# A change to a kernel

A Trainium2 kernel in Tile. Each change is traced through the code before it is run; then its result is given, and at the end why.

## The inputs

From the reference program:

~~~python
D_MODEL = 1024
BATCH = 1
SEQ = 2048
DEPTH = 1
D_INNER = D_MODEL
HEAD_DIM = 64
N_HEADS = D_INNER // HEAD_DIM
N_MIXERS = 2
GRID_W = 64
NA_ROWS = 8
NA_COLS = 16
NA_QBLOCK = 16
NA_KBLOCK = NA_QBLOCK + NA_COLS
DIL_PAIRS = ((128, 1), (512, 4), (2048, 16))
N_DIL_GROUPS = len(DIL_PAIRS)
RMS_EPS = 1e-6
NEG_INF = -1e30
kernel_name = "hybrid_natten_dilated_encoder"
_drawn_inputs = setup_inputs
def setup_inputs(seed: int = 0) -> dict:
    key = jax.random.key(seed)
    ks = jax.random.split(key, 10)
    f32 = jnp.float32
    n_in_a = 4 * D_INNER
    n_in_b = (3 * N_DIL_GROUPS + 1) * D_INNER
    return {
        "x": jax.random.normal(ks[0], (BATCH, SEQ, D_MODEL), f32),
        "norm_0": 1.0 + 0.02 * jax.random.normal(ks[1], (D_MODEL,), f32),
        "w_in_0": jax.random.normal(ks[2], (D_MODEL, n_in_a), f32) * D_MODEL ** -0.5,
        "rpb_0": 0.02 * jax.random.normal(ks[3], (N_HEADS, 2 * NA_ROWS - 1, 2 * NA_COLS - 1), f32),
        "w_out_0": jax.random.normal(ks[4], (D_INNER, D_MODEL), f32) * D_INNER ** -0.5,
        "norm_1": 1.0 + 0.02 * jax.random.normal(ks[5], (D_MODEL,), f32),
        "w_in_1": jax.random.normal(ks[6], (D_MODEL, n_in_b), f32) * D_MODEL ** -0.5,
        "w_out_1": jax.random.normal(ks[7], (D_INNER, D_MODEL), f32) * D_INNER ** -0.5,
        "norm_f": 1.0 + 0.02 * jax.random.normal(ks[8], (D_MODEL,), f32),
    }
def setup_inputs(seed=0):
    import zlib
    import numpy as np
    out = dict(_drawn_inputs(seed))
    spreads = {}
    factors = {'norm_0': 8.0, 'rpb_0': 24.106, 'norm_f': 8.985}
    for name, (base, spread) in spreads.items():
        noise = np.random.default_rng([zlib.crc32(name.encode()), seed]).standard_normal(out[name].shape)
        drawn = base * np.exp(spread * noise) if base else spread * noise
        out[name] = __import__('jax').numpy.asarray(drawn.astype(out[name].dtype))
    for name, factor in factors.items():
        out[name] = (out[name] * factor).astype(out[name].dtype)
    return out
~~~

## The kernel

This version passes the check below. Parts that the changes do not touch are left out, as marked.

~~~python
from contextlib import ExitStack
import numpy as np
import concourse.bass as bass
import concourse.tile as tile
from concourse import mybir
from concourse._compat import with_exitstack
from concourse.masks import make_identity
F32 = mybir.dt.float32
F32R = mybir.dt.float32r
BF16 = mybir.dt.bfloat16
I32 = mybir.dt.int32
AF = mybir.ActivationFunctionType
OP = mybir.AluOpType
PSUM = bass.MemoryType.PSUM
DRAM = bass.MemoryType.DRAM
S, D, H, HD = 2048, 1024, 16, 64
ROWS, GW, KH, KW = 32, 64, 8, 16
NK = D // 128
NU = 4 * D // 256
NP = H // 2
RPB_ROWS, RPB_W = 26, 32
EPS = 1e-6
ROOT = (0.703952253, 2.38924456)
ROOT_K = 2 * (2 * ROOT[0]) ** 2
# ... lines 25 to 30 stand in the diff
COL_TYPE = [0, 1, 1, 2]
TYPE_ROWS = [(0, 11), (-4, 11), (-4, 8)]
TYPE_COLS = [(0, 24), (-8, 24), (-8, 16)]
MASK_N = [[(u1 - u0) * (v1 - v0) for v0, v1 in TYPE_COLS] for u0, u1 in TYPE_ROWS]
MASK_ALL = sum(sum(n) for n in MASK_N[:2])
LAST_ALL = sum(MASK_N[2])
KINDS = {"q": 0, "k": 4, "v": 8, "g": 12}
def mask_table():
    out = []
    for t, (u0, u1) in enumerate(TYPE_ROWS):
        T = (0, 1, 3)[t]
        for c, (v0, v1) in enumerate(TYPE_COLS):
            C = (0, 1, 3)[c]
            half, qr, col, strip, kr, kc = np.ogrid[:2, T * 8:T * 8 + 8, :8, :(v1 - v0) // 8, T * 8 + u0:T * 8 + u1, :8]
            qc = C * 16 + half * 8 + col
# ... lines 46 to 49 left out
            out.append(np.where(ok, 0.0, NEG).astype(np.float32).reshape(128, -1))
    return np.concatenate(out, axis=1)
def strips(C):
    out = []
    for s in range(KEY_COLS[C][0] // 8, KEY_COLS[C][1] // 8):
        halves = [h for h in range(2) if abs(2 * C + h - s) <= 1]
        out.append((s, s - KEY_COLS[C][0] // 8, halves[0] * 64, len(halves) * 64))
    return out
@with_exitstack
def build(ctx, tc, x, xr, xt, wg, rpb, last, w_out, n0, nf, masks, out):
    nc = tc.nc
    ctx.enter_context(tc.manual_schedule())
    dram = ctx.enter_context(tc.tile_pool(name="dram", bufs=1, space=DRAM))
    qd = [dram.tile([128, S], F32, name=f"qd{p}") for p in range(NP)]
    kd = [dram.tile([128, S], F32, name=f"kd{p}") for p in range(NP)]
    sgd = [dram.tile([128, S], F32, name=f"sgd{p}") for p in range(NP)]
    vd = [dram.tile([4, S, 128], F32, name=f"vd{u}") for u in range(2)]
    ogd = [dram.tile([128, 4, NP, 128], F32, name=f"ogd{T}") for T in range(4)]
# ... lines 68 to 72 left out
    wp = pool("wp", 8)
    raw = pool("raw", 6)
    kp = pool("kp", 2)
    qp = pool("qp", 2)
    vp = pool("vp", 2)
    vhalf = []
    def vh(shape, dt, nm):
        if not vhalf:
            t = vp([128, 1024], dt, nm)
            vhalf.extend((t[:, :512], t[:, 512:]))
        return vhalf.pop(0)
    sp = pool("sp", 2)
    xp = pool("xp", 8)
    mkp = pool("mkp", 1)
    pt = pool("pt", 1)
    mp = pool("mp", 10)
    ep = pool("ep", 2)
    def sixths():
        t = pt([128, 3072], F32R, "sixths")
        return [t[:, i * 512:i * 512 + 512] for i in range(6)]
    lp = pool("lp", 1)
    ev = pool("ev", 8)
    rbp = pool("rbp", 3)
    tiny = ctx.enter_context(tc.tile_pool(name="tiny", bufs=6))
    banks = ctx.enter_context(tc.tile_pool(name="banks", bufs=8, space=PSUM))
    def bank(n, name):
        return banks.tile([128, n], F32, name=name, tag="bank")
    z = ev([128, 512], BF16, "z")
    nc.vector.memset(z, 0.0)
    zp = bank(512, "zp")
    for _ in range(8):
# ... lines 104 to 111 left out
    g0 = one.tile([128, NK], F32, name="g0")
    accs = [one.tile([128, 512], F32, name=f"acc{i}") for i in range(2)]
    nc.scalar.dma_start(g0, n0)
    def rsqrt(y, m, n):
        h = tiny.tile([128, 8], I32, name="h")[:, :n]
        a = tiny.tile([128, 8], F32, name="a")[:, :n]
        nc.vector.tensor_scalar(h, m.bitcast(I32), 1, None, op0=OP.arith_shift_right)
        nc.vector.tensor_scalar(y.bitcast(I32), h, -1, 0x5F3759DF, op0=OP.mult, op1=OP.add)
        for _ in range(3):
            nc.vector.tensor_tensor(a, y, y, OP.mult)
            nc.vector.scalar_tensor_tensor(a, a, -0.5, m, op0=OP.mult, op1=OP.mult)
            nc.vector.scalar_tensor_tensor(y, a, 1.5, y, op0=OP.add, op1=OP.mult)
    MK = []
    def load_masks():
        MK.append(mkp([128, MASK_ALL], BF16, "mk"))
# ... lines 127 to 130 left out
    woh, wol = {}, {}
    def load_item(it):
        kind, a, b = it
        t = raws[it] = raw([128, 512], F32, "raw")
        asked_at[it] = now()
        if kind == "x":
            nc.sync.dma_start(t, xt[a * 128:(a + 1) * 128, b * 512:(b + 1) * 512])
        elif kind == "w":
            nc.sync.dma_start(t, wg[a[0], :, 512 * b:512 * b + 512])
        else:
            nc.sync.dma_start(t, w_out[a * 128:(a + 1) * 128, b * 512:(b + 1) * 512])
# ... lines 142 to 209 left out
    units_two = [(k, j) for j in range(3) for k in "kqg"]
# ... lines 211 to 218 left out
    items, seen = [], set()
# ... lines 220 to 227 left out
    clock = [0.0]
    runs = [0]
    def now():
        return clock[0] + 26 * runs[0]
# ... lines 232 to 252 left out
        for _ in range(n):
# ... lines 254 to 264 left out
        while it in items[state["used"]:]:
# ... lines 266 to 273 left out
    def store(key, lag, f):
        n = len(later)
        while n and later[n - 1][0] > clock[0] + lag:
            n -= 1
        later.insert(n, (clock[0] + lag, key, f))
    def due(n):
        clock[0] += n
        while later and later[0][0] <= clock[0]:
            later.pop(0)[2]()
    written = set()
    def must(*keys):
        assert all(k in written for k in keys), keys
        for n in range(len(later) - 1, -1, -1):
            if later[n][1] in keys:
                for _ in range(n + 1):
                    later.pop(0)[2]()
                break
# ... lines 291 to 294 left out
    def give(kind, hp, c, t, bank_=False):
        while sum(e[1][0] in "kqg" for e in later) > 1:
# ... lines 297 to 299 left out
        to, at = (lambda o: lay(kind, o), of(kind, t)) if bank_ else (lambda o: o, t)
# ... lines 301 to 332 left out
        nc.scalar.activation(v, p, AF.Copy, scale=rth[:, t:t + 1] if t < 8 else 0.5)
# ... lines 334 to 336 left out
    order7 = (1, 6, 2, 7, 5, 4, 3)
    uses = {1: ("A11", "B11"), 2: ("A12", "B21"), 3: ("S4", "B22"), 4: ("A22", "T4"),
            5: ("S1", "T1"), 6: ("S2", "T2"), 7: ("S3", "T3")}
    quarter = {"A11": 0, "A12": 1, "A21": 2, "A22": 3}
    def seven_products(us, c0, X1, also):
        seq = [(n, P) for n in range(len(us)) for P in order7]
        last = len(us) - 1
        A, F, B, U = {}, {}, {}, {}
# ... lines 345 to 350 left out
        def form(n, P):
            src = A[n, uses[P][0]]
# ... lines 353 to 360 left out
        def product(n, P):
# ... lines 362 to 366 left out
            for k in range(4):
                c = slice(k * 128, k * 128 + 128)
                for m in range(3):
                    nc.tensor.matmul(B[n, P], t[:, int(m == 2), c], x[k][int(m == 1)],
                                     start=P in (1, 6, 5) and k == 0 and m == 0, stop=k == 3 and m == 2,
                                     skip_group_check=True)
# ... lines 373 to 377 left out
        def add(n, i, P):
# ... lines 379 to 401 left out
        def run():
            then = []
            for i, (n, P) in enumerate(seq):
                product(n, P)
                kind, j = us[n]
                now, then = then, []
# ... lines 408 to 434 left out
    def load_x(c0, f, k, to, cols=slice(0, 512)):
# ... lines 436 to 447 left out
    def load_v0(u, a, b, t=None, cols=slice(0, 512), by=nc.sync):
        key = u, a, b
        if key not in VR:
# ... lines 451 to 453 left out
    def split_v(u, a, b, ks=(0, 1), by=None, fresh=True):
# ... lines 455 to 485 left out
    def stage_one():
# ... lines 487 to 489 left out
        spot = mkp([128, 3, 512], F32, "spot")
        land = {f: [p([128, n], F32, "land")[:, :512] for _ in range(4)]
                for f, p, n in (("x22", xp, 512), ("x11", vh, 512))}
        land["x12"] = [kp([128, 960], F32, "land")[:, :512] for _ in range(2)] + [xp([128, 512], F32, "land") for _ in range(2)]
        sixth = sixths()
        land["x21"] = [spot[:, k] for k in range(3)] + [lp([128, 512], F32, "land")]
        slots = [(mp, 512)] * 8 + [(sp, 512)] * 2 + sixth[:2] + [(vh, 512)] * 4
# ... lines 497 to 499 left out
        def split(f, t, k, scale=None):
# ... lines 501 to 667 left out
        def t4():
# ... lines 669 to 673 left out
        def slot(*is_):
            return lambda: [ahead(i, -1) for i in is_]
        def t1(*ks):
            return lambda: [split("T1", land["x12"][k], k, "x11") for k in ks]
        v = lambda t: lambda: evac_v(1, t, ps[t])
        tile_v(4, some("T2", "x11", 0, 1, 2, 3))
        tile_v(5, v(4), t4, slot(-9), some("T3", "x22", 0, 1))
        tile_v(6, v(5), some("T3", "x22", 2, 3), slot(-8, -7))
        tile_v(7, v(6), lambda: diagonal(0), some("T4", "x21", 0), slot(-6))
        tile_v(0, v(7), lambda: spread_rstd(0), some("T4", "x21", 1), lambda: diagonal(1))
        tile_v(1, v(0), lambda: spread_rstd(1), t1(0, 1, 2))
        tile_v(2, v(1), t1(3), some("T4", "x21", 2, 3))
# ... lines 686 to 697 left out
    def stage_two():
        x12, x11, x21 = L2["x12"], L2["x11"], L2["x21"]
        x22 = [xp([128, 512], F32, "land") for _ in range(4)]
        sixth = sixths()
        for k in range(4):
            load_x(2, "x22", k, x22[k])
        slots = {"T2": [(mp, 512)] * 8,
                 "T3": [(sp, 512)] * 2 + sixth[:5] + [(lp, 512)],
                 "T4": [(vh, 512)] * 4 + [(mp, 512)] * 2 + [sixth[5], (qp, 512)]}
        def also(n, i):
            if n == 0:
                if i == 0:
                    load_ahead()
                    load_e(0, 0, xp)[0]()
                elif i == 1:
                    load_e(0, 0, xp)[1]()
                    load_masks()
                elif i == 2:
                    for f in load_e(order[1][0], 0, homes=accs):
# ... lines 717 to 726 left out
        ahead, run = seven_products(units_two, 2, X2, also)
# ... lines 728 to 734 left out
        def block(f, x, *ks):
            def g():
                if f not in X2:
                    X2[f] = [(xs([128, 512], F32R, "h"), xs([128, 512], F32R, "l")) for _ in range(4)]
                for k in ks:
# ... lines 740 to 748 left out
        def t123(*ks):
            def g():
                for k in ks:
                    a, b, c = x11[k], x12[k], x22[k]
                    nc.vector.tensor_tensor(c, c, b, OP.subtract)
                    nc.vector.tensor_tensor(b, b, a, OP.subtract)
                    nc.vector.tensor_tensor(a, a, c, OP.add)
            return g
        def t4(*ks):
            def g():
                for k in ks:
                    nc.vector.tensor_tensor(x21[k], x21[k], x11[k], OP.subtract)
            return g
        def form(f, x, *ks):
            def g():
                for k in ks:
                    h, l = (place_of(a) for a in slots[f][2 * k:2 * k + 2])
                    X2.setdefault(f, []).append((h, l))
                    split_to(h, l, x[k], None)
            return g
        def t1(*ks):
            def g():
                for k in ks:
                    split_to(*X2["B12"][k], x12[k], None)
                X2["T1"] = X2["B12"]
            return g
        pair(0, (8, 9), both(w(0, 3), lambda: spread_rstd(3)), both(lw(1, 0), block("B12", x12, 0, 1)), block("B12", x12, 2, 3),
             block("B22", x22, 0, 1))
        pair(0, (10, 11), both(v(0, 8, 9), block("B22", x22, 2, 3)), t123(0), t123(1), lw(1, 1))
        pair(0, (12, 13), v(0, 10, 11), t123(2), t123(3), both(t4(0, 1, 2, 3), lw(1, 2)))
        pair(0, (14, 15), both(v(0, 12, 13), w(1, 0)), both(w(1, 1), lw(1, 3)), w(1, 2), w(1, 3))
        pair(1, (12,), v(0, 14, 15), form("T2", x11, 0), form("T2", x11, 1))
        pair(1, (13,), both(v(1, 12), form("T2", x11, 2)), form("T2", x11, 3))
        pair(1, (14,), both(v(1, 13), form("T3", x22, 0)), form("T3", x22, 1))
        pair(1, (15,), both(v(1, 14), lambda: ahead(-9, -1)), form("T3", x22, 2), form("T3", x22, 3))
        pair(1, (8,), both(v(1, 15), lambda: ahead(-8, -1)), t1(0), t1(1), lambda: ahead(-7, -1))
        pair(1, (9,), both(v(1, 8), t1(2)), t1(3), lambda: ahead(-6, -1), form("T4", x21, 0))
        pair(1, (10,), both(v(1, 9), form("T4", x21, 1)), form("T4", x21, 2), form("T4", x21, 3))
        pair(1, (11,), both(v(1, 10), lambda: ahead(-5)), lambda: ahead(-4), both(lambda: ahead(-3), lambda: ahead(-2)),
             both(lambda: ahead(-1), v(1, 11)))
        for k in range(4):
            hh[k, 2], hl[k, 2] = X2["B11"][k]
            hh[k, 3], hl[k, 3] = X2["B12"][k]
            hh[4 + k, 2], hl[4 + k, 2] = X2["B21"][k]
            hh[4 + k, 3], hl[4 + k, 3] = X2["B22"][k]
        run()
    def projections():
        for n, (kind, j, ph, c) in enumerate(halves):
            state["half"] = n
            w = (KINDS[kind] + j, ph)
            for a in range(2):
                if n == len(halves) - 5 and a == 0:
                    for k in range(RES_EARLY):
                        load_res(*turns_[k])
                if n == len(halves) - 1:
                    if a == 0:
                        load_og(0)
                        load_og(1)
                    else:
                        store(("og0",), 9, lambda: split_og(0))
                consume(1)
                p = yield from group(w, a, c, n)
                state["event"] = clock[0]
# ... lines 812 to 818 stand in the diff
    lastp = {T: p for p, T in order}
    def slot(T, p):
        return 7 if p == lastp[T] else p - (p > lastp[T])
    def width(C):
        return KEY_COLS[C][1] - KEY_COLS[C][0]
    def load_k(p, T):
        r0, r1 = KEY_ROWS[T]
        n = (r1 - r0) * GW
        must(*[("k", p, c) for c in range(r0 // 8, (r1 + 7) // 8)])
        def keys():
            t = kp([128, 960], F32, "kt")
# ... lines 830 to 832 left out
    def load_q(p, T):
        must(("q", p, T))
        def queries():
            QT[p, T] = qp([128, 512], F32, "q")
            nc.sync.dma_start(QT[p, T], qd[p][:, T * 512:T * 512 + 512])
        return queries
    def load_v(p, T):
        r0, r1 = KEY_ROWS[T]
        must(*[("v", p // 4, t) for t in range(r0 // 2, (r1 + 1) // 2)])
# ... lines 842 to 844 left out
    def load_sg(p, T):
        must(("g", p, T))
        SG[p, T] = sp([128, 512], F32, "sgt")
        nc.sync.dma_start(SG[p, T], sgd[p][:, T * 512:T * 512 + 512])
    def load_e(p, ty, pool_=None, homes=None):
        r0, r1 = (4, 15) if ty == 0 else (0, 15)
        def rows(s):
            t = (homes[s] if homes else (pool_ or ep)([128, 512], F32, "e"))[:, :480]
# ... lines 853 to 855 left out
    def bias(p, ty, cty):
        m0 = sum(sum(n) for n in MASK_N[:ty]) + sum(MASK_N[ty][:cty])
# ... lines 858 to 860 left out
        for s in range(2):
            t = mp([128, 512], F32, "em")[:, :n]
            EM[p, ty, cty, s] = t
            (nc.gpsimd if attending[0] or not s else nc.vector).tensor_tensor(
                sh(t), E[p, s][:, u0 + 4:u1 + 4, v0 + 8:v1 + 8].rearrange("p u (s v) -> p s u v", v=8), sh(MK[0][:, m0:m0 + n]), OP.add)
    def load_last(p):
        if p % 2:
            ts = [mp([128, 512], F32, "em") for _ in range(6)]
        else:
            m = mkp([128, 1536], F32, "em")
            e = [ep([128, 512], F32, "em") for _ in range(2)]
            ts = [m[:, :288], m[:, 288:576], m[:, 576:960], m[:, 960:1344], e[0], e[1]]
        fs = []
        at = 0
        for cty, n in enumerate(MASK_N[2]):
            for s in range(2):
                EM[p, 2, cty, s] = t = ts.pop(0)[:, :n]
                fs.append(lambda t=t, a=at, n=n, s=s: nc.sync.dma_start(t, last[2 * p + s, :, a:a + n]))
            at += n
        return fs
    X, PT, O, ST = {}, {}, {}, {}
    def scores(i, between=None):
        p, T, cs = pairs[i]
# ... lines 884 to 886 left out
        for C in cs:
            c0, c1 = KEY_COLS[C]
            qs = slice(C * 128, C * 128 + 128)
            pst = [bank((r1 - r0) * (c1 - c0), f"s{s}") for s in range(2)]
            for s in range(2):
                a = slice(s * 64, s * 64 + 64)
                nc.tensor.matmul(pst[s], qt[a, qs], kt[a, :r1 - r0, c0:c1].rearrange("p r (s c) -> p s r c", c=8), start=True, stop=True)
            got.append((C, pst))
        ST[i] = st = tiny.tile([128, 12], F32, name="st")
        for j, (C, pst) in enumerate(got):
            n = (r1 - r0) * width(C)
            X[i, C] = [xp([128, 512], F32, f"x{s}")[:, :n] for s in range(2)]
            for s in range(2):
                o = 2 * j + s
                nc.vector.tensor_tensor_reduce(X[i, C][s], pst[s], EM[p, ROW_TYPE[T], COL_TYPE[C], s], -1.0, 1e38,
                                               OP.add, OP.min, st[:, o:o + 1])
            if between and j == 0:
                between()
            for s in range(2):
                o = 2 * j + s
                nc.scalar.activation(X[i, C][s], X[i, C][s], AF.Exp, bias=st[:, o:o + 1], scale=-1.0,
                                     accum_out=st[:, 4 + o:5 + o])
    def normalise(i, both=False, between=None):
        st = ST.pop(i)
        nc.vector.reciprocal(st[:, 8:12], st[:, 4:8])
        for j, C in enumerate(pairs[i][2]):
            if j and between:
                between()
            for s in range(2):
                o = 8 + 2 * j + s
                if both and j:
                    nc.scalar.activation(X[i, C][s], X[i, C][s], AF.Copy, scale=st[:, o:o + 1])
                else:
                    nc.gpsimd.tensor_scalar(X[i, C][s], X[i, C][s], st[:, o:o + 1], 1.0, op0=OP.mult, op1=OP.mult)
    def split(C):
        return [b for b in strips(C) if b[3] == 128], [b for b in strips(C) if b[3] == 64]
    def places(m):
        p, T = order[m]
        put, at = {}, [1024, 1024]
        for C in range(4):
            full, part = split(C)
            for b, blk in enumerate(full):
# ... lines 929 to 931 left out
            for blk in part:
                for s in range(2):
                    h = blk[2] // 64
                    put[C, blk[0], s, h] = at[h]
                    at[h] += 64
        return put
    def turns(m):
        p, T = order[m]
        k = 8 * (KEY_ROWS[T][1] - KEY_ROWS[T][0])
        put = places(m)
        PT[m] = t = pt([128, 3072], F32, "pta").rearrange("p (h c) -> p h c", h=2)
        banks_ = {}
        def copy(b):
            w = (512, 512, 384)[b]
            for h in range(2):
                (nc.vector.tensor_copy if h else lambda o, i_: nc.scalar.activation(o, i_, AF.Copy))(
                    t[:k, h, b * 512:b * 512 + w], banks_[b, h][:k, :w])
        for b in range(2):
            for h in range(2):
                banks_[b, h] = bank(512, f"ph{h}")
            if b == 0:
                banks_[2, 0], banks_[2, 1] = bank(384, "ph0"), bank(384, "ph1")
            lists = [[], []]
            for C in (2 * b, 2 * b + 1):
                full, part = split(C)
                for blks in (full, part):
                    for blk in blks:
                        for s in range(2):
                            for h in range(2):
                                if (C, blk[0], s, h) in put:
                                    lists[h].append((put[C, blk[0], s, h], C, s, blk[1] * k))
            for h in range(2):
                lists[h].sort()
            for n in range(max(len(l) for l in lists)):
                for h in range(2):
                    if n < len(lists[h]):
                        o, C, s, at = lists[h][n]
                        q = slice(64 * h, 64 * h + 64)
                        nc.tensor.transpose(banks_[o // 512, h][:k, o % 512:o % 512 + 64], X[2 * m + b, C][s][q, at:at + k], ident[q, q])
# ... lines 971 to 973 left out
    def values(i):
        p, T, cs = pairs[i]
        k = 8 * (KEY_ROWS[T][1] - KEY_ROWS[T][0])
        put = places(i // 2)
        if cs[0] == 0:
            O[p, T] = bank(512, "o")
# ... lines 980 to 982 left out
        for C in cs:
            X.pop((i, C))
            full, part = split(C)
            for b, (strip, _, q0, nq) in enumerate(full + part):
                for s in range(2):
                    h = slice(q0 // 64, (q0 + nq) // 64)
                    at = put[C, strip, s, h.start]
                    to = o[s * 64:s * 64 + 64, C * 128 + q0:C * 128 + q0 + nq]
                    nc.tensor.matmul(to.rearrange("d (h q) -> d h q", q=64) if nq > 64 else to,
                                     vt[:k, strip, s * 64:s * 64 + 64], t[:k, h, at:at + 64] if nq > 64 else t[:k, h.start, at:at + 64],
                                     start=b == 0, stop=b == len(full + part) - 1, skip_group_check=True)
        if cs[1] == 3:
            del VT[p, T]
            og = ev([128, 512], F32, "og")
            nc.vector.tensor_tensor(og, o, SG.pop((p, T)), OP.mult)
            def keep():
# ... lines 999 to 1011 stand in the diff
        for j in range(2):
            nc.sync.dma_start(accs[j], bass.AP(tensor=nf.tensor, offset=nf.offset + 512 * j,
                                               ap=[[0, 128], [1, 512]]))
            store(("nf", j), 36, lambda j=j: nc.scalar.activation(accs[j], accs[j], AF.Copy, scale=float(D) ** 0.5 * NF_SCALE))
# ... lines 1016 to 1035 stand in the diff
    def split_og(n):
        t = G[n]
# ... lines 1038 to 1058 stand in the diff
                nc.vector.tensor_tensor(y[:, s], ps[:, s], xr[:, s], OP.add)
            for k, s in enumerate(cut):
                to = st[:, (j if k == 0 else 5):(j if k == 0 else 5) + 1]
                nc.scalar.activation(xr[:, s], y[:, s], AF.Square, scale=0.5 ** 0.5, accum_out=to)
            if j == 0:
                nc.vector.tensor_scalar(st[:, 6:7], st[:, 0:1], 0.5 * D * EPS, None, op0=OP.add)
# ... lines 1065 to 1071 stand in the diff
            return
        nc.vector.tensor_tensor(y, ps, xr, OP.add)
        def square():
            nc.scalar.activation(xr, y, AF.Square, scale=0.5 ** 0.5, accum_out=st[:, j:j + 1])
            squared[0] += 1
        store(("y", n, j), 5, square)
    def finish(n):
        y, st = Y[n]
        h, r, a = st[:, 2:3], st[:, 3:4], st[:, 4:5]
        def root():
# ... lines 1082 to 1087 stand in the diff
            nc.vector.tensor_scalar(r.bitcast(I32), a.bitcast(I32), -1, 0x5EDFFFF9, op0=OP.mult, op1=OP.add)
            nc.vector.scalar_tensor_tensor(a, r, h, r, op0=OP.mult, op1=OP.mult)
            nc.vector.scalar_tensor_tensor(r, a, 0.5 * ROOT[1], r, op0=OP.subtract, op1=OP.mult)
            nc.vector.scalar_tensor_tensor(a, r, h, r, op0=OP.mult, op1=OP.mult)
            nc.vector.scalar_tensor_tensor(a, a, 10 / (3 * ROOT_K), a, op0=OP.subtract, op1=OP.mult)
            nc.vector.scalar_tensor_tensor(r, a, 5 / ROOT_K ** 2, r, op0=OP.add, op1=OP.mult)
        def scale():
            if n == tiles - 1:
                nc.scalar.activation(y[0], y[0], AF.Copy, scale=r)
                nc.vector.tensor_scalar(y[1], y[1], r, None, op0=OP.mult)
            else:
                for j in range(2):
                    nc.vector.scalar_tensor_tensor(y[j], y[j], r, late["nf"][j], op0=OP.mult, op1=OP.mult)
        def send():
            for j in range(2):
                (nc.scalar if n == tiles - 1 and j == 0 else nc.sync).dma_start(
                    out[n * 128:n * 128 + 128, 512 * j:512 * j + 512], y[j])
        if ended[0]:
            store(("y", n), 12, root)
            store(("y", n), 24, scale)
            store(("y", n), 44, send)
        else:
            roots.append((clock[0] + 8, n, root, scale, send))
    roots = []
    ended = [False]
    def run_roots(most=99):
        while roots and most and (roots[0][0] <= clock[0] or ended[0]):
            most -= 1
            _, n, root, scale, send = roots.pop(0)
# ... lines 1117 to 1130 stand in the diff
        if rows_due():
            split_og(n)
            ready["split"] += 1
            return True
    def outputs():
        loaded_at = late["loaded_at"] = {0: -1e9, 1: -1e9}
        def more_rows():
            load_res(*turns_[ready["res"]])
# ... lines 1139 to 1145 stand in the diff
            if ready["res"] < min(squared[0] + RES_BUFS, k + 3, len(turns_)):
# ... lines 1147 to 1153 stand in the diff
            while n >= ready["loaded"]:
                ahead(k)
# ... lines 1156 to 1163 stand in the diff
            who = {slot(n // 4, q): q for q in range(NP)}
            for i in range(NK):
                gh, gl = G[n][i]
                q = who[i]
                while (q, j) not in woh:
                    consume(1, True)
                if k < 6 and i % 2 == 0:
                    consume(1)
                nc.tensor.matmul(p, gh, woh[q, j], start=(i == 0), stop=False)
                yield 1
                nc.tensor.matmul(p, gl, woh[q, j], start=False, stop=False)
                yield 1
                nc.tensor.matmul(p, gh, wol[q, j], start=False, stop=(i == NK - 1))
                yield 1
                ahead(k, i)
            while k >= ready["res"]:
                more_rows()
            add_rows(n, j, p)
# ... lines 1182 to 1187 stand in the diff
    first = 16
    amount[0] -= first / 2
    amount[1] += first
# ... lines 1191 to 1197 stand in the diff
    alive = [True]
    def feed(n, calm=0):
        credit[0] += n
        while credit[0] > 0 or credit[0] > -calm_debt and clock[0] - state["event"] < calm:
            if alive[0]:
                got = next(fill, None)
                if got is None:
                    alive[0] = False
                    continue
            else:
                got = next(outs, None)
                if got is None:
                    due(max(credit[0], 0.0))
# ... lines 1211 to 1213 left out
            due(got)
    def later_loads(fs, lag, step):
        for k, f in enumerate(fs):
            store(("load",), lag + k * step, f)
    def all_loads():
        while any(e[1][0] == "load" for e in later):
            later.pop(0)[2]()
    def next_sums(m):
        return next((n for n in range(m + 1, cycles) if order[n][1] < 2), None)
    def begin(m):
        all_loads()
# ... lines 1225 to 1230 stand in the diff
            nx = order[m + 1]
            later_loads([load_q(*nx), load_k(*nx)], 7, 5)
            if nx[1] == 3:
                later_loads(load_last(nx[0]), 15, 1.5)
        if m == 0:
            bias(0, 0, 2)
            tables(1, 0, 1)
    def tables(m, *ctys):
        p, T = order[m]
# ... lines 1240 to 1244 left out
    attending[0] = True
    for m in range(cycles + 1):
        a = amount[m] - 8
        begin(m)
        feed(8)
        if m:
            due_here = []
            quiet[0] = True
            if a < 12 and m > 8 and m % 2:
# ... lines 1254 to 1259 stand in the diff
                run_roots(1)
            for k in range(3):
                if m == 1 and k == 2:
                    pass
                elif a > 12 or not any(due_here) and (k < 1 or k < 2 and m > 8 and m % 2 == 0):
                    got = split_rows()
                    due_here.append(got)
                    if not got:
                        consume(1, turn=True)
                    elif a < 12 and m % 2 == 0 and len(items) - state["used"] == 8:
                        feed(a * 0.2)
                        consume(1, turn=True)
                feed(a * 0.2)
        else:
            feed(a * 0.6)
        quiet[0] = False
        feed(a * 0.4, 8 if a > 12 else 4)
        sums = next_sums(m) == m + 1
        if m:
            turns(m - 1)
            first_sums = m + 2 if m + 2 in pair_steps else m + 1 if sums and m + 1 not in pair_steps else None
            if first_sums:
                after = tiny.tile([128, 12], F32, name="st")
                nc.gpsimd.tensor_scalar(after[:88, 0:1], PT[m - 1][:88, 1, 0:1], ones[:88, 0:1], 1.0, op0=OP.mult, op1=OP.mult)
                tables(first_sums, 0, 1)
# ... lines 1285 to 1290 stand in the diff
                tables(m + 1, 2)
            if m == 0:
                feed(first)
            scores(2 * m + 1, lambda: normalise(2 * m))
            if m == 0:
                consume(2, turn=True)
        if m:
            values(2 * m - 2)
            values(2 * m - 1)
        runs[0] += 1
        for n in range(2, 24):
            if n < 8 and m == n - 2 or n == 8 and m == 5 or n in pair_steps and m == n - 3:
                for f in load_e(order[n][0], ROW_TYPE[order[n][1]], homes=accs if n >= 8 and n % 4 == 0 else None):
                    f()
        if m == 20:
            late_loads()
    ended[0] = quiet[0] = True
# ... lines 1308 to 1313 stand in the diff
    import ml_dtypes
    from concourse.bass_utils import run_bass_kernel_spmd as _run
    x = np.asarray(inputs["x"]).reshape(S, D)
    xp = x.reshape(4, 8, 8, 8, D).transpose(0, 2, 1, 3, 4).reshape(S, D)
    xc = x.reshape(ROWS, 8, 8, D).transpose(0, 2, 1, 3).reshape(S, D)
    pad = np.zeros((H, RPB_ROWS, RPB_W), np.asarray(inputs["rpb_0"]).dtype)
    pad[:, 6:6 + 2 * KH - 1, :2 * KW - 1] = np.asarray(inputs["rpb_0"])
    pad = pad.reshape(H, -1)
    spread = np.stack([pad[:, (9 - r) * RPB_W + 7 - c:][:, :480] for h in range(0, 16, 8) for r in range(8) for c in range(h, h + 8)],
# ... lines 1323 to 1325 left out
    last, at = [], MASK_ALL
    for (v0, v1), n in zip(TYPE_COLS, MASK_N[2]):
        t = spread.reshape(H, 128, 15, 32)[:, :, u0 + 4:u1 + 4, v0 + 8:v1 + 8]
        t = t.reshape(H, 128, u1 - u0, (v1 - v0) // 8, 8).transpose(0, 1, 3, 2, 4).reshape(H, 128, n)
        last.append(np.where(masks[:, at:at + n] == 0, t, np.float32(NEG)))
        at += n
    w = np.asarray(inputs["w_in_0"]).reshape(NK, 128, NU, 256).transpose(2, 1, 0, 3)
    wg = np.array([w[u] if KINDS["v"] <= u < KINDS["g"] else w[u].reshape(128, NK, 2, 128).transpose(0, 2, 1, 3).reshape(128, NK, 256)
                   for u in range(NU)]).reshape(NU, 128, 2 * D)
    arrays = {
        "x": np.ascontiguousarray(xp),
        "xr": np.ascontiguousarray(xc),
# ... lines 1338 to 1340 left out
        "last": np.ascontiguousarray(np.concatenate(last, axis=2)),
        "w_out": np.ascontiguousarray(np.asarray(inputs["w_out_0"])),
        "n0": np.ascontiguousarray(np.asarray(inputs["norm_0"]).reshape(NK, 128).T),
# ... lines 1344 to 1347 left out
    args = [nc.dram_tensor(f"in_{n}_dram", a.shape, mybir.dt.from_np(a.dtype), kind="ExternalInput").ap()
            for n, a in arrays.items()]
    args.append(nc.dram_tensor("out_0_dram", (S, D), F32, kind="ExternalOutput").ap())
    with tile.TileContext(nc) as tc:
        build(tc, *args)
    r = _run(nc, [{f"in_{n}_dram": a for n, a in arrays.items()}], core_ids=[0])
    y = r.results[0]["out_0_dram"].reshape(4, 8, 8, 8, D).transpose(0, 2, 1, 3, 4)
    return np.ascontiguousarray(y).reshape(1, S, D)
~~~

## The check

Each version is built for the chip and then run in the instruction-level simulator with its race detector on. The run must end, and the outputs must be finite and agree with the reference within bounds. A version can fail by a data race, a semaphore race, a deadlock, NaN or inf, wrong values, a read of memory that it has not written, or a refusal by the build. The simulator fills memory that was never written with NaN and refuses most reads of bytes that still belong to an earlier tile. Tile gives a tile its slot at its first write; tiles of one tag take their slots in the order in which the code first writes them, while other ready work may be reordered; a deadlock over slots is found when the kernel is built. The race detector takes semaphore waits and drains, with what follows from them, as order. Queue order serves between TensorE's matmuls and transposes, except in the row-tile case below; on another engine it does not order a compute instruction's write after an earlier compute instruction's read, whatever the distance. It also counts as data races, when nothing orders them, two engines on one PSUM bank and 32-partition quadrant, reads included; two matmuls from different row tiles of one tiling mode into one bank and quadrant; and two Pool instructions in which different Q7 cores both read or both write the same 16 partitions, the cores being counted from each operand's start partition. A wait on an engine's compute instruction covers its earlier compute instructions. Most reads of SBUF or PSUM bytes last written under another tensor's name are refused, padding included.

## Change 1, to the kernel above

~~~diff
--- before.py
+++ after.py
@@ -25,6 +25,7 @@
 NF_SCALE = -2 * ROOT[0] * 0.375 * ROOT_K ** 2
 NEG = -1e30
 RES_BUFS, RES_EARLY = 3, 1
+PLAIN = 6
 KEY_ROWS = [(0, 11), (4, 19), (12, 27), (20, 32)]
 KEY_COLS = [(0, 24), (8, 40), (24, 56), (40, 64)]
 ROW_TYPE = [0, 1, 1, 2]
@@ -812,7 +813,7 @@
                 give(kind, 2 * j + a, c, p, True)
             state["done_halves"] = n + 1
     KT, VT, QT, EM, SG, E = {}, {}, {}, {}, {}, {}
-    LAST, stored_at = {}, {}
+    stored_at = {}
     order = [(p, 0) for p in range(NP)] + [(p, T) for p in range(NP) for T in (1, 2)] + [(p, 3) for p in range(NP)]
     pairs = [(p, T, (h, h + 1)) for p, T in order for h in (0, 2)]
     N = len(pairs)
@@ -999,13 +1000,6 @@
                 nc.sync.dma_start(ogd[T][:, :, slot(T, p)], og.rearrange("p (i q) -> p i q", i=4))
                 written.add(("og", p, T))
                 stored_at[p, T] = clock[0]
-            def direct():
-                t = lp([128, 512], F32R, "last")
-                LAST[T] = h, l = t[:, :256], t[:, 256:]
-                nc.scalar.activation(h, og[:, :256], AF.Copy)
-                nc.vector.tensor_tensor(l, og[:, :256], h.bitcast(F32), OP.subtract)
-            if T == 3 and p == lastp[T]:
-                store(("last", T), 2, direct)
             store(("og", p, T), 4, keep)
     late = {}
     def late_loads():
@@ -1016,20 +1010,14 @@
         late["nf"] = accs
     RES, G, Y = {}, {}, {}
     tiles = S // 128
-    def parts(n):
-        T, i = divmod(n, 4)
-        return NK - 1 if T == 3 and i < 2 else NK
     def og_ready(n):
         T = n // 4
-        return all(("og", p, T) in written and clock[0] - stored_at[p, T] >= 12 for p in range(NP)
-                   if slot(T, p) < parts(n))
-    def whole(n):
-        return parts(n) == NK or n // 4 in LAST
+        return all(("og", p, T) in written and clock[0] - stored_at[p, T] >= 12 for p in range(NP))
     def load_og(n):
         T, i = divmod(n, 4)
-        must(*[("og", p, T) for p in range(NP) if slot(T, p) < parts(n)])
+        must(*[("og", p, T) for p in range(NP)])
         G[n] = t = wp([128, NK, 128], F32, "ograw")
-        nc.sync.dma_start(t[:, :parts(n)], ogd[T][:, i, :parts(n)])
+        nc.sync.dma_start(t, ogd[T][:, i])
     def load_res(n, j):
         RES[n, j] = rbp([128, 512], F32, "xr")
         nc.sync.dma_start(RES[n, j], x[n * 128:n * 128 + 128, 512 * j:512 * j + 512])
@@ -1038,21 +1026,18 @@
         state["event"] = clock[0]
         h, l = wp([128, NK, 128], F32R, "gh"), wp([128, NK, 128], F32R, "gl")
         for j in range(2):
-            s = slice(4 * j, min(4 * j + 4, parts(n)))
+            s = slice(4 * j, 4 * j + 4)
             nc.scalar.activation(h[:, s], t[:, s], AF.Copy)
             nc.vector.tensor_tensor(l[:, s], t[:, s], h[:, s].bitcast(F32), OP.subtract)
-        G[n] = [(h[:, i], l[:, i]) for i in range(parts(n))]
-        if parts(n) < NK:
-            q = slice(n % 4 * 128, n % 4 * 128 + 128)
-            G[n].append((LAST[n // 4][0][:, q], LAST[n // 4][1][:, q]))
+        G[n] = [(h[:, i], l[:, i]) for i in range(NK)]
     squared = [0]
     def add_rows(n, j, ps):
         xr = RES.pop((n, j))
         state["event"] = clock[0]
-        if j == 0:
-            Y[n] = [], tiny.tile([128, 8], F32, name="st3")
-        y, st = (raw if j else ev)([128, 512], F32, "y"), Y[n][1]
-        Y[n][0].append(y)
+        if n not in Y:
+            Y[n] = [None, None], tiny.tile([128, 8], F32, name="st3")
+        y, st = (raw if j and n < 3 else ev)([128, 512], F32, "y"), Y[n][1]
+        Y[n][0][j] = y
         if n == tiles - 1:
             cut = [slice(0, 256), slice(256, 512)] if j else [slice(0, 512)]
             for s in cut:
@@ -1065,7 +1050,7 @@
                 nc.scalar.activation(st[:, 7:8], st[:, 6:7], AF.Sqrt)
             else:
                 nc.vector.tensor_scalar(st[:, 7:8], st[:, 1:2], st[:, 6:7], None, op0=OP.add)
-            w = (raw if j else ev)([128, 512], F32, "yw")
+            w = ev([128, 512], F32, "yw")
             nc.vector.scalar_tensor_tensor(w, y, 0.5 ** 0.5 / NF_SCALE, late["nf"][j], op0=OP.mult, op1=OP.mult)
             Y[n][0][j] = w
             squared[0] += 1
@@ -1082,6 +1067,12 @@
             if n == tiles - 1:
                 nc.scalar.activation(h, st[:, 5:6], AF.Sqrt, bias=st[:, 7:8], scale=1.0)
                 nc.vector.reciprocal(r, h)
+                return
+            if ended[0]:
+                nc.vector.tensor_scalar(h, st[:, 0:1], st[:, 1:2], 0.5 * D * EPS, op0=OP.add, op1=OP.add)
+                nc.scalar.activation(h, h, AF.Sqrt)
+                nc.vector.reciprocal(r, h)
+                nc.vector.tensor_scalar(r, r, 0.5 ** 0.5 / NF_SCALE, None, op0=OP.mult)
                 return
             nc.vector.tensor_scalar(h, st[:, 0:1], st[:, 1:2], 0.5 * D * EPS, op0=OP.add, op1=OP.add)
             nc.vector.tensor_scalar(a.bitcast(I32), h.bitcast(I32), 1, None, op0=OP.arith_shift_right)
@@ -1117,14 +1108,14 @@
             root()
             store(("y", n), 18, scale)
             store(("y", n), 36, send)
-    turns_ = [(0, 0), (1, 0), (2, 0), (0, 1), (1, 1), (2, 1)] + [(n, j) for n in range(3, tiles) for j in range(2)]
+    turns_ = [(0, 0), (1, 0), (2, 0), (0, 1), (1, 1), (2, 1)] + [(n, j) for n in range(3, PLAIN) for j in range(2)]
     place = {}
     for k, (n, j) in enumerate(turns_):
         place.setdefault(n, k)
     ready = dict(loaded=2, split=1, res=RES_EARLY)
     def rows_due():
         n = ready["split"]
-        return (n < ready["loaded"] and "turn" in ready and place[n] <= ready["turn"] + 3 and now() - late["loaded_at"][n] >= 40 and whole(n) \
+        return (n < ready["loaded"] and "turn" in ready and place[n] <= ready["turn"] + 3 and now() - late["loaded_at"][n] >= 40 \
                 and sum(1 if hasattr(g, "rearrange") else 2 for g in G.values()) <= 6)
     def split_rows():
         n = ready["split"]
@@ -1139,7 +1130,7 @@
             ready["res"] += 1
         def ahead(k, i=0):
             n = ready["loaded"]
-            if n < tiles and place[n] <= k + 4 and og_ready(n):
+            if n < PLAIN and place[n] <= k + 4 and og_ready(n):
                 load_og(n)
                 loaded_at[n] = now()
                 ready["loaded"] += 1
@@ -1147,7 +1138,7 @@
                 more_rows()
             n = ready["split"]
             ready["turn"] = k
-            if ended[0] and n < ready["loaded"] and place[n] <= k + 2 and now() - loaded_at[n] >= 28 and whole(n):
+            if ended[0] and n < ready["loaded"] and place[n] <= k + 2 and now() - loaded_at[n] >= 28:
                 split_og(n)
                 ready["split"] += 1
         for k, (n, j) in enumerate(turns_):
@@ -1156,8 +1147,6 @@
                 if n >= ready["loaded"]:
                     yield None
             while n >= ready["split"]:
-                while not whole(ready["split"]):
-                    yield None
                 split_og(ready["split"])
                 ready["split"] += 1
             p = bank(512, "po")
@@ -1182,6 +1171,150 @@
             if j == 1:
                 del G[n]
                 finish(n)
+    PAIRS = [(n, n + 1) for n in range(PLAIN, tiles - 2, 2)] + [(tiles - 1, tiles - 2)]
+    A, F, B, U, R, T4 = {}, {}, {}, {}, {}, {}
+    quarters = {"B11": (0, 0), "B12": (0, 1), "B21": (1, 0), "B22": (1, 1)}
+    def load_quarter(f, k, to):
+        r, c = quarters[f]
+        R[f, k] = to
+        nc.sync.dma_start(to, w_out[(4 * r + k) * 128:(4 * r + k + 1) * 128, c * 512:c * 512 + 512])
+    def land_first():
+        spot = mkp([128, 3, 512], F32, "land")
+        homes = [spot[:, i] for i in range(3)] + [kp([128, 960], F32, "land")[:, :512]]
+        homes += [mp([128, 512], F32, "land") for _ in range(4)] + [qp([128, 512], F32, "land"), sp([128, 512], F32, "land")]
+        which = [(f, k) for f in ("B12", "B11") for k in range(4)] + [("B22", 0), ("B22", 1)]
+        return [lambda w=w, h=h: load_quarter(*w, h) for w, h in zip(which, homes)]
+    def land_rest():
+        for w in [("B22", 2), ("B22", 3)] + [("B21", k) for k in range(4)]:
+            load_quarter(*w, mp([128, 512], F32, "land"))
+    def sum_T1():
+        for k in range(4):
+            nc.gpsimd.tensor_tensor(R["B11", k], R["B12", k], R["B11", k], OP.subtract)
+    def sums_T23(ks):
+        for k in ks:
+            nc.gpsimd.tensor_tensor(R["B12", k], R["B22", k], R["B12", k], OP.subtract)
+            nc.gpsimd.tensor_tensor(R["B22", k], R["B22", k], R["B11", k], OP.subtract)
+    def sum_T4():
+        for k in range(4):
+            nc.vector.tensor_tensor(R["B21", k], R["B21", k], R["B22", k], OP.subtract)
+    TF = {}
+    plain_of = {"B11": (0, 0), "B21": (1, 0), "B22": (1, 1)}
+    def split_quarter(f, homes):
+        src = {"T1": "B11", "T2": "B22", "T3": "B12", "T4": "B21"}[f]
+        TF[f] = []
+        for k in range(4):
+            h, l = homes.pop(0), homes.pop(0)
+            t, h, l = R[src, k], h() if callable(h) else h, l() if callable(l) else l
+            nc.scalar.activation(h, t, AF.Copy)
+            nc.vector.tensor_tensor(l, t, h.bitcast(F32), OP.subtract)
+            TF[f].append((h, l))
+    def fresh(p, n=512):
+        return lambda: p([128, n], F32R, "t")[:, :512]
+    def load_rows_of(m, f):
+        n, half = PAIRS[m][int(f[1]) - 1], int(f[2]) - 1
+        T, i = divmod(n, 4)
+        must(*[("og", p, T) for p in range(NP) if slot(T, p) // 4 == half])
+        A[m, f] = raw([128, 512], F32, "raw")
+        nc.sync.dma_start(A[m, f].rearrange("p (k q) -> p k q", k=4), ogd[T][:, i, 4 * half:4 * half + 4])
+    def form_rows(m, P):
+        src = A[m, uses[P][0]]
+        F[m, P] = t = wp([128, 2, 512], F32R, "f")
+        nc.scalar.activation(t[:, 0], src, AF.Copy)
+        nc.vector.tensor_tensor(t[:, 1], src, t[:, 0].bitcast(F32), OP.subtract)
+    def sum_rows(m, f):
+        a, b, o = {"S1": ("A21", "A22", OP.add), "S2": ("S1", "A11", OP.subtract),
+                   "S3": ("A11", "A21", OP.subtract), "S4": ("A12", "S2", OP.subtract)}[f]
+        A[m, f] = xp([128, 512], F32, "s") if f in ("S1", "S2") else A[m, {"S3": "A21", "S4": "A12"}[f]]
+        nc.gpsimd.tensor_tensor(A[m, f], A[m, a], A[m, b], o)
+    def load_rest_of(m, j, k):
+        n = PAIRS[m][j]
+        RES[n, k] = (qp if (j, k) == (1, 0) else rbp)([128, 512], F32, "xr")
+        nc.sync.dma_start(RES[n, k], x[n * 128:n * 128 + 128, 512 * k:512 * k + 512])
+    def rows_product(m, P):
+        n0, n1 = PAIRS[m]
+        if P in (1, 6, 5):
+            B[m, P] = bank(512, "py")
+            for Q in {1: (2,), 6: (7, 4), 5: (3,)}[P]:
+                B[m, Q] = B[m, P]
+        t = F.pop((m, P))
+        f = uses[P][1]
+        for k in range(4):
+            c = slice(k * 128, k * 128 + 128)
+            xh, xl = TF[f][k]
+            for i, (a, b) in enumerate(((0, xh), (0, xl), (1, xh))):
+                nc.tensor.matmul(B[m, P], t[:, a, c], b, start=P in (1, 6, 5) and k == 0 and i == 0, stop=k == 3 and i == 2,
+                                 skip_group_check=True)
+                due(1)
+        if P == 1:
+            U[m, 1] = ep([128, 512], F32, "p1")
+            nc.scalar.activation(U[m, 1], B[m, 1], AF.Copy)
+        elif P == 2:
+            add_rows(n0, 0, B[m, 2])
+        elif P in (6, 7):
+            U[m, P] = xp([128, 512], F32, "u")
+            nc.vector.tensor_tensor(U[m, P], B[m, P], U[m, 1], OP.add)
+            to = (n0, 1) if P == 6 else (n1, 1)
+            r = RES.pop(to)
+            nc.gpsimd.tensor_tensor(U[m, P], U[m, P], r, OP.add)
+            RES[to] = U[m, P]
+            if P == 7:
+                r = RES.pop((n1, 0))
+                nc.gpsimd.tensor_tensor(U[m, 1], U[m, 1], r, OP.add)
+                RES[n1, 0] = U[m, 1]
+        elif P == 5:
+            add_rows(n1, 1, B[m, 5])
+        elif P == 4:
+            add_rows(n1, 0, B[m, 4])
+            finish(n1)
+        else:
+            add_rows(n0, 1, B[m, 3])
+            finish(n0)
+    def rows_by_seven():
+        for f, (r, c) in plain_of.items():
+            TF[f] = [(woh[4 * r + k, c], wol[4 * r + k, c]) for k in range(4)]
+        seq = [(0, 1), (1, 1), (0, 2), (1, 2)] + [(m, P) for m in (0, 1) for P in order7 if P not in (1, 2)]
+        seq += [(m, P) for m in range(2, len(PAIRS)) for P in order7]
+        at = {s: i for i, s in enumerate(seq)}
+        todo = {}
+        def on(i, f, *a):
+            todo.setdefault(i, []).append((f, a))
+        for i, s in enumerate(seq):
+            if i >= 4:
+                on(i - 3, form_rows, *s)
+        for m in range(len(PAIRS)):
+            s = at[m, 6] if m < 2 else at[m, 1]
+            first = s - (5 if m == 1 else 7)
+            if m:
+                if m == 1:
+                    names = ((first, "A21"), (first, "A22"))
+                else:
+                    names = ((first, "A21"), (first, "A22"), (first + 2, "A11"), (first + 3, "A12"))
+                for i, f in names:
+                    on(i, load_rows_of, m, f)
+                for i, f in ((2, "S1"), (2, "S2"), (2, "S3"), (3, "S4")) if m == 1 else ((4, "S1"), (4, "S2"), (5, "S3"), (7, "S4")):
+                    on(first + i, sum_rows, m, f)
+            for d, j, k in ((-2, 0, 1), (-2, 0, 0), (-1, 1, 1), (0, 1, 0)):
+                if m > 1:
+                    on(s + d, load_rest_of, m, j, k)
+                elif (j, k) != (0, 0) and (m, j, k) != (0, 0, 1):
+                    on(s + d, load_rest_of, m, j, k)
+        for f in ("S1", "S2", "S3", "S4"):
+            sum_rows(0, f)
+        sum_T4()
+        split_quarter("T2", [a[k, 1] for k in range(4) for a in (woh, wol)])
+        sixth = sixths()
+        split_quarter("T3", [fresh(lp)] + [fresh(vh)] * 2 + [fresh(sp)] + sixth[:4])
+        for i, (m, P) in enumerate(seq):
+            rows_product(m, P)
+            if i == 0:
+                spot = mkp([128, 3, 512], F32R, "t1")
+                split_quarter("T1", [spot[:, j] for j in range(3)] + [fresh(kp, 960)] + sixth[4:6] + [fresh(vh)] * 2)
+            if i == 1:
+                split_quarter("T4", [fresh(mp)] * 6 + [fresh(kp, 960), fresh(mp)])
+            for d in sorted(todo):
+                if d <= i:
+                    for f, a in sorted(todo.pop(d), key=lambda e: e[0] is form_rows):
+                        f(*a)
     cycles = len(order)
     dense, end_of_it = 16.5, 24
     amount = [dense] * 25
@@ -1191,7 +1324,7 @@
     for m in range(8, 24):
         amount[m] += 1.5 if m % 2 == 0 else -1.5
     calm_debt = 3
-    amount += [(96 * (12 - len(units_two)) + 546 - sum(amount) - first - end_of_it) / (cycles - 25)] * (cycles - 25) + [end_of_it]
+    amount += [(96 * (12 - len(units_two)) + 48 * PLAIN - sum(amount) - first - end_of_it) / (cycles - 25)] * (cycles - 25) + [end_of_it]
     fill = projections()
     outs = outputs()
     credit = [0.0]
@@ -1225,6 +1358,12 @@
         quiet[0] = False
         if m >= 1:
             later_loads([lambda: load_sg(*order[m - 1])], 1, 0)
+        if m == cycles - 1:
+            later_loads(land_first(), 1, 0.7)
+        if m == cycles:
+            later_loads([land_rest], 4, 0)
+            later_loads([lambda f=f, i=i: load_rows_of(i, f) for f in ("A11", "A12") for i in range(2)], 6, 0.5)
+            later_loads([lambda f=f: load_rows_of(0, f) for f in ("A21", "A22")], 10, 0.5)
         if m < cycles:
             later_loads([lambda: load_v(*order[m])], 4, 0)
         if m + 1 < cycles:
@@ -1254,6 +1393,10 @@
                 normalise(2 * m - 1, True, lambda: due_here.append(split_rows() or consume(1, turn=True)))
             else:
                 normalise(2 * m - 1, True)
+            if m == cycles:
+                sum_T1()
+                sums_T23(range(2))
+                sums_T23(range(2, 4))
             if a > 12:
                 run_roots()
             elif not rows_due():
@@ -1285,6 +1428,8 @@
         if m == cycles:
             all_loads()
             feed(6)
+            for s in ((0, 1), (1, 1), (0, 2), (1, 2)):
+                form_rows(*s)
         else:
             scores(2 * m)
             if sums:
@@ -1308,6 +1453,9 @@
     store(("roots",), 8, run_roots)
     while next(outs, 0) != 0:
         due(1)
+    for e in ((0, 0, 0), (1, 0, 0), (0, 0, 1)):
+        load_rest_of(*e)
+    rows_by_seven()
     due(1e9)
 def kernel(**inputs):
     import concourse.bacc as _bacc
~~~

### Trace

1. The hunks in order.
- `PLAIN = 6`; `LAST` and `direct()` go, with their `lp` tile.
- `parts` and `whole` go; `load_og` and `split_og` take all 8 slots.
- `add_rows`: `Y[n]` is indexed by `j`; `raw` holds `y` only for `j` and `n < 3`.
- `finish`: once `ended[0]`, a Sqrt and reciprocal.
- `turns_` stops at tile 5; `rows_due` and `ahead` lose `whole`.
- The new block forms seven products per pair of row tiles, using `raw, wp, xp, ep, rbp, qp, ev`, PSUM banks, and `mkp, kp, mp, sp, lp, vp, pt` for weights.
- `amount` uses `48 * PLAIN`; loads are queued at `m == cycles - 1` and `m == cycles`; sums, four `form_rows` and the final call are added.

2. Is the algebra right? `sum_T1` leaves T1 = B12-B11 in `R["B11"]`. `sums_T23` leaves T3 = B22-B12 in `R["B12"]` and T2 = B22-T1 in `R["B22"]`. `sum_T4` leaves B21-T2. S1 to S4 follow Winograd.
- C11: bank 1 holds P1, then P1+P2, with `U[m,1]` copied between.
- `U[m,6]` = P6+P1+x and is the residual for (n0,1). P3 adds onto P5's bank, so C12 = P5+P3+P6+P1.
- Bank 6 then holds P6+P7; `U[m,7]` adds P1 and x for (n1,1), and P5 gives C22.
- P4 lands on the same bank; `U[m,1]`+x supplies P1, so C21 = P6+P7+P4+P1.
All four close, and T4's sign agrees with the plus.

3. Do the accumulate flags hold? `start` is set only for P in (1, 6, 5) at the first matmul; P2, P7, P4 and P3 continue on written bits. The Trainium skill's PSUM page says a matmul without `first_mm` adds where the bit is set, that engine reads do not change bits, and that a synchronised mid-group read is allowed. Each read is on the same bank tile as the next matmul's write, so the tracker orders them. Each group has its own bank.

4. Row maps. `order` is printed with p rising to 7 for every T, so `lastp[T] = 7` and `slot(T, p) = p`. `A[m, f]` takes slots 4*half to 4*half+3, and `load_quarter` takes `w_out` rows (4r+k)*128. `PAIRS` is (6,7), (8,9), (10,11), (12,13), (15,14), covering 6 to 15 once each.

5. The overwritten plain weights: `split_quarter("T2", [a[k, 1] ...])` writes the places of B12. `plain_of` names B11, B21 and B22 only, and the plain outputs have all been issued by then.

6. Schedule of `seq`: indices 0 to 3 are (0,1),(1,1),(0,2),(1,2); pair 0's rest is 4 to 8, pair 1's 9 to 13, then 14, 21, 28 begin pairs. For s = `at[m,1]`: loads at s-7, s-7, s-5, s-4; S1 and S2 at s-3, S3 at s-2, S4 at s. Forms run three early: P1 at s-3, P6 s-2, P2 s-1, P7 s, P5 s+1, P4 s+2, P3 s+3. Could S4, in place over A12, beat P2's form? That form is at s-1, so no. S3 over A21 follows S1 at s-3. For m=1 the sums fall at 6 and 7, and the form of (1,6) at 6 is sorted last.

7. `raw`, 6 slots: the preloads are exactly six. At i=4 two more need slots; A11 of pair 0 ended with S3 and its A21 with the form at 2. At i=9 live tiles are A12 and A22 of pair 1 plus A21, A22, A11 of pair 2: five. At s, three old and two new: five. Old `y` tiles in `raw` come from n < 3, whose turns are the first six, cycles before the end.

8. `mp`, 10 slots: six `em` for p=7 plus four landed at `cycles - 1` make 10. `land_rest` takes six after those scores. T4 needs seven: B11's four ended with T1's split and B22's two with T2's, leaving B21's four and six free. k=0..2 use six, k=3 uses `kp` and one `mp`, by which time B21's first has been split.

9. Other weight homes. `mkp` (one buffer): p=6's `em` is read at m=30, `land` comes at m=31, `t1` after T3's split. `kp`: the landed tile beside the last keys, then T1's and T4's one each. `sp`: SG of order[30] and the landed tile, SG of order[31] replacing the former. `sixths()` follows the last `values`. The home lists count 8, 8, 8, 8. Code choosing `vhalf` elsewhere is partly left out; the visible uses take halves in even numbers.

10. `wp`, 8 slots: could the four early forms block on G tiles freed only by later matmuls, whose banks need later VectorE work? The credit sum equals 288 + 48*6, and `feed(6)` adds more, so at most tiles 4 and 5 remain: four G tiles plus four F make 8. It fits.

11. Rests, `rbp` 3 slots: three preloads after `outs`; the square of (5,1) may still be in `later`. The third load would then wait, but that ACT square is issued at a `due(1)` in product 0 and needs nothing behind that load. In-loop: (7,1) after i=3, read at 5; (7,0) in `qp` after i=4, read at 5. For m>1 they arrive at s-2, s-2, s-1 and s, before s+1, s+2 and s+3.

12. `ep` 2: both `U[m,1]` of pairs 0 and 1 fit; pair 2's at i=14 follows the squares at clocks 101 and 161. `xp`: at most six. `ev`: tile 6 sends at clock 152, tile 7 at 140; with the last pair's `y` and `w` the count stays within 8.

13. Is `R["B22", 2]` set when `sums_T23(range(2, 4))` runs? `land_rest` has lag 4; `feed(8)` starts with credit above -4, so the clock moves by more than 4. Also `must` needs ("og", p, 3) only from i=14, over 160 ticks after `keep` was queued with lag 4.

14. `finish`: h = half the sum of squares plus 0.5*D*EPS; r = sqrt(0.5)/(NF_SCALE*sqrt(h)), and `late["nf"]` carries sqrt(D)*NF_SCALE, giving sqrt(D/(2h)). Squares at lag 5 precede the root at 12. GpSimd operands are all SBUF; the sums that read PSUM are on VectorE, each with one PSUM input.

15. Weighing: no fault found. The riskiest access is T4's seventh `mp` tile against B21's four live ones, closed by `split_quarter` finishing with k=0 before k=3 asks. Next is the `wp` demand at the four early forms, closed by the credit total. The forecast is a pass, with doubt left for `vhalf` and the omitted feed lines.

Verdict before the run: it passes the check (chance of passing: 80 in 100).

### Result

The version passed the check.

## Why change 1 passed

A near version deadlocked:

~~~text
DeadlockException: Deadlock detected!
Tile x1_10857 (needed by I-10859, InstCustomDveAnt from kernel.py::902) is waiting for a slot of tag 'xp' of pool 'xp' (bufs=8); all of that tag's slots are held by land_10714, land_10715, land_10716, x0_10835, x0_10841, x0_10856, x1_10836, x1_10842.
If the tiles on a line above must be live at the same time, raise bufs= for their tag or give some of them another tag.
  line 1500, in kernel: with tile.TileContext(nc) as tc:
~~~

From that version to this one (the hunks that bear on the fault; 5 others are left out):

~~~diff
--- before.py
+++ after.py
@@ -1180,34 +1180,35 @@
         nc.sync.dma_start(to, w_out[(4 * r + k) * 128:(4 * r + k + 1) * 128, c * 512:c * 512 + 512])
     def land_first():
-        homes = [xp([128, 512], F32, "land") for i in range(3)] + [mp([128, 512], F32, "land") for _ in range(4)]
-        homes.append(kp([128, 960], F32, "land")[:, :512])
-        which = [(f, k) for k in range(2) for f in ("B22", "B12", "B11")] + [("B22", 2), ("B12", 2)]
+        spot = mkp([128, 3, 512], F32, "land")
+        homes = [spot[:, i] for i in range(3)] + [kp([128, 960], F32, "land")[:, :512]]
+        homes += [mp([128, 512], F32, "land") for _ in range(4)] + [qp([128, 512], F32, "land"), sp([128, 512], F32, "land")]
+        which = [(f, k) for f in ("B12", "B11") for k in range(4)] + [("B22", 0), ("B22", 1)]
         return [lambda w=w, h=h: load_quarter(*w, h) for w, h in zip(which, homes)]
     def land_rest():
-        homes = [mp([128, 512], F32, "land") for _ in range(6)] + [kp([128, 960], F32, "land")[:, :512], sp([128, 512], F32, "land")]
-        which = [("B11", 2)] + [(f, 3) for f in ("B22", "B12", "B11")] + [("B21", k) for k in range(4)]
-        for w, h in zip(which, homes):
-            load_quarter(*w, h)
-    def sums_of(f, ks):
+        for w in [("B22", 2), ("B22", 3)] + [("B21", k) for k in range(4)]:
+            load_quarter(*w, mp([128, 512], F32, "land"))
+    def sum_T1():
+        for k in range(4):
+            nc.gpsimd.tensor_tensor(R["B11", k], R["B12", k], R["B11", k], OP.subtract)
+    def sums_T23(ks):
         for k in ks:
-            if f == "T3":
-                nc.gpsimd.tensor_tensor(R["B22", k], R["B22", k], R["B12", k], OP.subtract)
-            elif f == "T1":
-                nc.vector.tensor_tensor(R["B12", k], R["B12", k], R["B11", k], OP.subtract)
-            elif f == "T2":
-                R["T2", k] = qp([128, 512], F32, "t2") if k == 3 else lp([128, 512], F32, "t2") if k == 0 else vh([128, 512], F32, "t2")
-                nc.gpsimd.tensor_tensor(R["T2", k], R["B11", k], R["B22", k], OP.add)
-            else:
-                nc.vector.tensor_tensor(R["B21", k], R["B21", k], R["T2", k], OP.subtract)
+            nc.gpsimd.tensor_tensor(R["B12", k], R["B22", k], R["B12", k], OP.subtract)
+            nc.gpsimd.tensor_tensor(R["B22", k], R["B22", k], R["B11", k], OP.subtract)
+    def sum_T4():
+        for k in range(4):
+            nc.vector.tensor_tensor(R["B21", k], R["B21", k], R["B22", k], OP.subtract)
     TF = {}
     plain_of = {"B11": (0, 0), "B21": (1, 0), "B22": (1, 1)}
-    def split_quarter(f, ks, homes):
-        src = {"T1": "B12", "T2": "T2", "T3": "B22", "T4": "B21"}[f]
-        for k in ks:
-            t, h = R[src, k], homes.pop(0)
-            l = t.bitcast(F32R)
+    def split_quarter(f, homes):
+        src = {"T1": "B11", "T2": "B22", "T3": "B12", "T4": "B21"}[f]
+        TF[f] = []
+        for k in range(4):
+            h, l = homes.pop(0), homes.pop(0)
+            t, h, l = R[src, k], h() if callable(h) else h, l() if callable(l) else l
             nc.scalar.activation(h, t, AF.Copy)
             nc.vector.tensor_tensor(l, t, h.bitcast(F32), OP.subtract)
-            TF.setdefault(f, []).append((h, l))
+            TF[f].append((h, l))
+    def fresh(p, n=512):
+        return lambda: p([128, n], F32R, "t")[:, :512]
     def load_rows_of(m, f):
         n, half = PAIRS[m][int(f[1]) - 1], int(f[2]) - 1
~~~

The likeliest place to break was parking: ten `w_out` quarter tiles land during the last attention cycle, while its own tiles are live. There `scores(2 * m)` and `scores(2 * m + 1)` each write four `xp` tiles (two `C`, two `s`), and the transposes that read them come in the next cycle. Eight live tiles fill the eight slots.

The near version's `land_first` put three quarters in `xp`: `homes = [xp([128, 512], F32, "land") for i in range(3)]`. Its message lists `land_10714`, `land_10715`, `land_10716` and five x tiles as holders, with `x1_10857` waiting. The near version's calls of its sums and splits are not printed, but the message shows the three landed tiles still held when the second `scores` asks for a ninth slot; in this version those calls come after the last scores.

This version's homes are `spot` in `mkp`, one `kp`, four `mp`, one `qp` and one `sp`; none is `xp`. Each has room: the `mkp` tile of p=6 was last read by order[30]'s scores, `mp` holds six `em` plus four, and `kp`, `qp` and `sp` each have a second slot. The deciding rule is the message's: tiles of a tag that must be live together may not exceed `bufs`. In the new block `xp` is first used by `sum_rows(0, f)`, after the last `turns`.

On a chip. No chip run of this version is shown, and a pass in the simulator leaves that open.

The trace in hindsight. The forecast was right. Steps 8 and 9 did most of the deciding: six `em` plus four landed tiles are ten in `mp`, and the `mkp`, `kp` and `sp` homes are free when taken.

The trace is incomplete at the near version's place. Step 12 counts `xp` as "at most six" for the new block only; the eight score tiles of the last cycle, and that no landed tile shares their tag, are never counted, nor is the `qp` home. Step 10's "at most tiles 4 and 5 remain" rests on a credit total that ignores `yield None` and left-out `feed` lines. The pass settles that `wp` and `vhalf` found slots.

To carry over. When a change parks early-loaded tiles in pools that an earlier phase still uses, count that phase's simultaneously live tiles per tag at the moment of landing, and find where the code releases the parked tiles.
